# A change to a kernel

A Trainium2 kernel in Tile. Each change is traced through the code before it is run; then its result is given, and at the end why.

## The inputs

From the reference program:

~~~python
D_MODEL = 1024
BATCH = 1
SEQ = 512
DEPTH = 1
CHUNK = 64
CONV_CH = D_MODEL
CONV_WIDTH = 31
SG_WIDTH = D_MODEL
SG_HEADS = 8
SG_HEAD_DIM = SG_WIDTH // SG_HEADS
SG_BLOCK = 128
N_GROUPS = 4
EXPERTS_PER_GROUP = 8
N_EXPERTS = N_GROUPS * EXPERTS_PER_GROUP
TOP_K = 2
D_EXPERT = D_MODEL // 2
EXPERT_BLOCK = 256
IN_COLS = 2 * CONV_CH + 2 * SG_WIDTH + 2 * D_MODEL
EPS = 1e-6
DEPTH_2 = 2
N_META = 16
MIX_WIDTH = D_MODEL
ATTN_WIDTH = MIX_WIDTH // 2
CONV_WIDTH_2 = MIX_WIDTH - ATTN_WIDTH
HEAD_DIM = 64
N_Q_HEADS = ATTN_WIDTH // HEAD_DIM
N_KV_HEADS = 2
GROUP = N_Q_HEADS // N_KV_HEADS
KV_WIDTH = N_KV_HEADS * HEAD_DIM
CONV_GROUPS = 8
CONV_K = 3
WINDOW = 128
BLOCK = 128
LEAD_PAD = BLOCK - N_META
ROPE_THETA = 500000.0
ROT_DIM = HEAD_DIM // 4
D_FF = 4 * D_MODEL
IN_WIDTH = ATTN_WIDTH + 2 * KV_WIDTH + 3 * CONV_WIDTH_2
_drawn_inputs = setup_inputs
def setup_inputs(seed=0):
    out = dict(first_inputs(seed))
    for name, value in second_inputs(seed + 1).items():
        if name != "x":
            out[name + "_2"] = value
    return out
def setup_inputs(seed=0):
    import zlib
    import numpy as np
    out = dict(_drawn_inputs(seed))
    spreads = {}
    factors = {'sg_ln_g': 8.712,
     'b_sg': 18.482,
     'b_router_group': 50.854,
     'b_router_expert': 31.675,
     'sinks_2': 8.0,
     'conv_b': 3.312,
     'conv_ln_g': 5.864,
     'conv_ln_b': 6.898,
     'b_conv_out': 2.813,
     'sg_ln_b': 23.046,
     'b_sg_out': 3.339,
     'b_out': 3.79,
     'norm_ffn_g': 5.009}
    for name, (base, spread) in spreads.items():
        noise = np.random.default_rng([zlib.crc32(name.encode()), seed]).standard_normal(out[name].shape)
        drawn = base * np.exp(spread * noise) if base else spread * noise
        out[name] = __import__('jax').numpy.asarray(drawn.astype(out[name].dtype))
    for name, factor in factors.items():
        out[name] = (out[name] * factor).astype(out[name].dtype)
    return out
~~~

## The kernel

This version passes the check below. Parts that the changes do not touch are left out, as marked.

~~~python
from collections import deque
from contextlib import ExitStack
import numpy as np
import concourse.bacc as _bacc
import concourse.bass as bass
import concourse.tile as tile
from concourse import mybir
from concourse.bass import ds
from concourse.bass_utils import run_bass_kernel_spmd
F32 = mybir.dt.float32
F32R = mybir.dt.float32r
BF16 = mybir.dt.bfloat16
I32 = mybir.dt.int32
AF = mybir.ActivationFunctionType
ALU = mybir.AluOpType
AX = mybir.AxisListType
PSUM = bass.MemoryType.PSUM
D = 1024
KC = 8
T = 512
NT = 4
EPS = 1e-6
TAPS = 31
UNIT = 1024
NE = 32
NSTAT = 2
NHEAVY = 6
# ... lines 28 to 34 stand in the diff
        self.at, n = {}, 0
        for name, w in spec:
            self.at[name] = (n, w)
            n += w
        self.n = n
C1 = Cols([
    ("g_mix", 8), ("b_a1", 8), ("b_a2", 8), ("b_u", 8), ("b_ga", 8), ("b_gb", 8),
    ("conv_b", 8), ("cln_g", 8), ("cln_b", 8), ("b_co", 8), ("b_so", 8), ("b_out", 8),
    ("g_ffn", 8), ("g_fin", 8), ("g_sg", 8), ("conv_w", 8 * TAPS),
])
CS = Cols([
    ("ident", 128), ("tri", 128), ("ii", 64), ("eye32", 32), ("iota64", 64), ("iota128", 128), ("iota32", 32),
    ("g4", 4), ("e8", 8), ("sort", 32), ("cap", 32), ("off", 1), ("pid", 1), ("p64", 1),
])
C2 = Cols([("pre", 8), ("post", 8), ("mpre", 8), ("mpost", 8), ("ag", 4), ("cg", 4), ("cw", 12)])
class Stream:
    def __init__(self, nc, raw, parts, ahead):
        self.nc, self.raw, self.parts, self.ahead = nc, raw, parts, ahead
        self.todo, self.ready, self.split = deque(), deque(), 0
        self.late, self.lag = deque(), False
    def plan(self, *sources):
        self.todo.extend((s, True) for s in sources)
    def plan_raw(self, *sources):
        self.todo.extend((s, False) for s in sources)
    def _emit(self):
        nc = self.nc
        src, cut = self.todo.popleft()
        src = src() if callable(src) else src
        w = self.raw.tile([128, UNIT], F32, tag="raw", name="raw")
        nc.sync.dma_start(w, src)
        if not cut:
            self.ready.append((w, None))
            return
        hi = self.parts.tile([128, UNIT], F32R, tag="whi", name="whi")
        lo = self.parts.tile([128, UNIT], F32R, tag="wlo", name="wlo")
        nc.scalar.activation(hi, w, AF.Copy)
        self.late.append((lo, w, hi))
        if not self.lag:
            self.lower()
        self.ready.append((hi, lo))
        self.split += 1
    def lower(self):
        while self.late:
            lo, w, hi = self.late.popleft()
            self.nc.vector.tensor_tensor(lo, w, hi.bitcast(F32), op=ALU.subtract)
    def begin(self, n, parts):
        src, m = [self.todo.popleft()[0] for _ in range(n)], UNIT // parts
        w = [self.raw.tile([128, UNIT], F32, tag="raw", name="raw") for _ in range(n)]
        for _ in range(n):
            self.ready.append((self.parts.tile([128, UNIT], F32R, tag="whi", name="whi"),
                               self.parts.tile([128, UNIT], F32R, tag="wlo", name="wlo")))
            self.split += 1
        pieces = [(i, slice(j * m, j * m + m)) for j in range(parts) for i in range(n)]
        self.cuts = deque((w[i], self.ready[i], s) for i, s in pieces)
        return [lambda i=i, s=s: self.nc.sync.dma_start(w[i][:, s], src[i][:, s]) for i, s in pieces]
    def cut(self, n):
        for _ in range(n):
            w, (hi, lo), s = self.cuts.popleft()
            self.nc.scalar.activation(hi[:, s], w[:, s], AF.Copy)
            self.nc.vector.tensor_tensor(lo[:, s], w[:, s], hi[:, s].bitcast(F32), op=ALU.subtract)
    def get(self, ahead=None):
        self.prefetch(1 + (self.ahead if ahead is None else ahead))
        u = self.ready.popleft()
        if u[1] is not None:
            self.split -= 1
        return u
    def prefetch(self, n):
        while self.todo and (not self.ready or self.split < n and len(self.ready) - self.split < 6):
            self._emit()
class Kernel:
    def __init__(self, tc, a, dbg=None):
        self.tc, self.nc, self.a, self.dbg = tc, tc.nc, a, dbg or {}
        self.bg = deque()
    def run_bg(self, n):
        while n > 0 and self.bg:
            n -= self.bg.popleft()()
    def split(self, hi, lo, src):
        self.nc.scalar.activation(hi, src, AF.Copy)
        self.nc.vector.tensor_tensor(lo, src, hi.bitcast(F32), op=ALU.subtract)
    def mm3(self, out, whi, wlo, xhi, xlo, first, last):
# ... lines 115 to 177 left out
    def chunk(self, name, dt=F32):
        return self.ck.tile([128, T], dt, tag="ck", bufs=39, name=name)
    def bank(self, name, shape=(128, T)):
        return self.ps.tile(list(shape), F32, tag="bank", bufs=8, name=name)
    def block1(self, x1):
        nc, tc, a, ws = self.nc, self.tc, self.a, self.ws
        chunk, bank, col = self.chunk, self.bank, self.col
# ... lines 185 to 209 left out
        held = []
# ... lines 211 to 234 left out
        with ExitStack() as es:
            rp = es.enter_context(tc.tile_pool(name="rp1", bufs=1, side="right", reuse_waits="tile"))
            def tmp(name, dt=F32):
                return rp.tile([128, T], dt, tag="tmp", bufs=5, name=name)
            def small(name):
                return rp.tile([128, NT], F32, tag="small", bufs=4, name=name)
            act(rp.tile([128, 1], F32, name="soon"), self.eps, AF.Sqrt)
# ... lines 242 to 244 left out
            loads = [lambda c=c: nc.sync.dma_start(x1[c], a["xT"][c]) for c in range(KC)]
# ... lines 246 to 250 left out
            for c in range(KC):
                if c in (0, 4):
                    ws.cut(1)
                hi, lo = chunk("gh", F32R), chunk("gl", F32R)
                act(hi, x1[c], AF.Copy, scale=col("g_mix", c))
# ... lines 256 to 258 left out
                act(sq[c], x1[c], AF.Square)
                stt(lo, x1[c], col("g_mix", c), hi.bitcast(F32), op0=ALU.mult, op1=ALU.subtract)
# ... lines 261 to 266 left out
            rsb = chunk("rsb")
# ... lines 268 to 273 left out
            def rms_rows(diag):
# ... lines 275 to 277 left out
                act(rp.tile([128, 1], F32, name="early"), self.eps, AF.Sigmoid)
                bg.extend((1.3, lambda c=c: normed(c)) for c in range(KC))
                bg.append(first.pop())
            def normed(c):
                n, hl = tmp("xn"), (chunk("xnh", F32R), chunk("xnl", F32R))
                stt(n, x1[c], col("g_mix", c), rsb, op0=ALU.mult, op1=ALU.mult)
# ... lines 284 to 288 left out
            wst = rp.tile([128, 8, 128], F32, name="wst")
            rows = {}
            ones_r = rp.tile([2, 128], F32R, name="ones_r")
            act(ones_r, self.ones[:2], AF.Copy)
            ypad = TAPS - 1
            A, y = [None] * KC, x1
            def padded(name):
                return rp.tile([128, T + ypad], F32, tag="A", bufs=KC, name=name)
            def tap(c, i):
                s = A[c][:, i:i + T]
# ... lines 299 to 348 left out
            def cn_out(c):
                tt(y[c], y[c], state["r"], op=ALU.mult)
                act(y[c], y[c], AF.Silu, bias=col("cln_b", c), scale=col("cln_g", c))
                yn.append((chunk("yh", F32R), chunk("yl", F32R)))
# ... lines 353 to 371 left out
            for c in range(KC):
# ... lines 373 to 401 left out
                if c == 4:
                    for h in range(2):
                        def row(i, n=1):
                            return bass.AP(tensor=a["rows"].tensor, offset=a["rows"].offset + i * D + h * T, ap=[[0, n], [1, T]])
                        rows["v", h] = chunk("bv")[:2], chunk("bvh", F32R)[:2], chunk("bvl", F32R)[:2]
                        nc.gpsimd.dma_start(rows["v", h][0], row(0, 2))
                        for i in (1, 2):
                            rows[i, h] = chunk("sgr")[:2]
# ... lines 410 to 417 left out
            st = rp.tile([128, NT, 2, 6], F32, name="st")
            for h in range(2):
# ... lines 420 to 435 left out
                for t in range(NT):
                    v[t][h] = chunk("v")
# ... lines 438 to 441 left out
            mv = rp.tile([128, NT, 2], F32, name="mv")
# ... lines 443 to 457 left out
            sgb = [chunk("sgb") for _ in range(2)]
# ... lines 459 to 465 left out
            for c in range(KC):
                p = bank("p")
                products([p], xn)
                uc = chunk("u")
# ... lines 470 to 484 left out
            def head(h):
# ... lines 486 to 494 left out
                s[h] = chunk("sh", F32R), chunk("sl", F32R)
                lag(*s[h], sv)
            mixb = []
            def gate_b(c):
                p = bank("p")
                products([p], xn)
                mixb.append(chunk("gb") if c < 6 else padded("gb")[:, :T])
# ... lines 502 to 519 left out
            for c in range(KC):
                p = bank("p")
                products([p], xn)
                ga.append(chunk("ga"))
# ... lines 524 to 528 left out
            def conv_out(c, p):
                stt(ga[c], p, col("b_co", c), ga[c], op0=ALU.add, op1=ALU.mult)
                tt(mixb[c], mixb[c], ga[c], op=ALU.add)
                mix.append((chunk("mh", F32R), chunk("ml", F32R)))
# ... lines 533 to 541 left out
    def mixed(self, x1, mix, rp, rt):
        nc = self.nc
        wr = rp.tile([128, KC, 4 + NE], F32, name="wr")
        nc.sync.dma_start(wr, self.a["wr"])
        x = []
        for c in range(KC):
            x.append(self.chunk("x0"))
            nc.sync.dma_start(x[c], self.a["xT"][c])
        acc, hg = self.chunk("acc"), [None] * KC
        tok = rt.tile([128, NT, D], F32, name="tok")
        pl = [self.bank("pl") for _ in range(NT)]
        def tokens(c):
# ... lines 554 to 556 left out
            p = self.bank("pt")
# ... lines 558 to 565 left out
        for c in range(KC):
# ... lines 567 to 571 left out
            nc.vector.scalar_tensor_tensor(x1[c], p, self.col("b_out", c), x[c], op0=ALU.add, op1=ALU.add)
            hg[c] = self.chunk("hg")
            nc.vector.tensor_scalar(hg[c], x1[c], self.col("g_ffn", c), None, op0=ALU.mult)
            if c == 0:
                nc.scalar.activation(acc, x1[c], AF.Square)
            else:
                sq = self.chunk("sq")
                nc.scalar.activation(sq, x1[c], AF.Square)
                nc.vector.tensor_tensor(acc, acc, sq, op=ALU.add)
                tokens(c - 1)
            if c == KC - 2:
                nc.scalar.activation(rp.tile([128, 1], F32, name="warm"), self.eps, AF.Sqrt)
# ... lines 584 to 590 left out
    def router(self, acc, tok, pl, rp):
        nc, a = self.nc, self.a
        V, tt = nc.vector, nc.vector.tensor_tensor
        def new(name, *shape, dt=F32, pool=None):
            return (pool or rp).tile([128] + list(shape), dt, name=name)
        def keep(name, *shape, dt=F32):
            return new(name, *shape, dt=dt, pool=self.cp)
        def first(name, vals, m, iota, n):
            e = new(name + "_e", NT, n)
            tt(e, vals, m[:, :, None].to_broadcast([128, NT, n]), op=ALU.is_equal)
            io = iota[:, None, :].to_broadcast([128, NT, n])
            tt(e, e, io, op=ALU.mult)
# ... lines 603 to 605 left out
            tt(o, io, i[:, :, None].to_broadcast([128, NT, n]), op=ALU.is_equal)
# ... lines 607 to 616 left out
        for h in range(2):
            for t in range(NT):
                hh[t][h] = self.chunk("hh", F32R)
                nc.scalar.activation(hh[t][h], tok[:, t, h * 512:h * 512 + 512], AF.Copy, scale=r[:, t:t + 1])
        self.hh, self.hl = hh, hl
        def lower(h):
            for t in range(NT):
                hl[t][h] = self.chunk("hl", F32R)
# ... lines 625 to 642 left out
        A = []
# ... lines 644 to 647 left out
        A = [t.rearrange("p t g e -> p t (g e)") for t in A]
# ... lines 649 to 670 left out
        gt = [self.chunk("gt") for _ in range(2)]
# ... lines 672 to 706 left out
        def rows():
# ... lines 708 to 710 left out
            rwT = self.chunk("rwT")
# ... lines 712 to 722 left out
        def keys():
# ... lines 724 to 733 left out
            for i in range(2):
                kd.append(self.chunk("kd"))
                self.diag(kd[i], self.key[i], self.TT)
        def keys_rows(i):
            pb, kb = self.bank("pb"), self.chunk("keyb")
# ... lines 739 to 811 left out
    def setup(self, g):
        blocks, table = self.groups[g], self.rwp if g else self.rw
        nb = len(blocks)
        P = []
        for i in range(2):
            pt = self.chunk("P", F32R)[:, :2 * nb * 128].rearrange("p (t n) -> p t n", t=2)
            for b, ps in enumerate(blocks):
                n = len(ps)
                m = 128 // n
                io = self.cst("iota128", m)
                self.nc.vector.tensor_tensor(
                    pt[:, :, b * 128:b * 128 + 128].rearrange("p t (q j) -> p t q j", q=n),
                    io[:, None, None, :].to_broadcast([128, 2, n, m]),
                    table[:, 2 * i:2 * i + 2, ps[0]:ps[0] + n, None].to_broadcast([128, 2, n, m]), op=ALU.is_equal)
            P += [pt[:, 0], pt[:, 1]]
        self.xg[g] = [[self.chunk("xg", F32R) for _ in range(4)] for _ in blocks]
        self.onehot[g] = P
    def gather(self, g, *cs):
        blocks, P = self.groups[g], self.onehot[g]
        n = 128 * len(blocks)
        pg = [self.bank("pg") for _ in cs]
        for s, src in enumerate((self.hh, self.hl)):
            for p, c in zip(pg, cs):
                for t in range(NT):
                    self.nc.tensor.matmul(p[:, s * n:s * n + n], src[t][c // 4][:, (c % 4) * 128:(c % 4) * 128 + 128],
                                          P[t], start=t == 0, stop=t == NT - 1)
        for p, c in zip(pg, cs):
            for b, ps in enumerate(blocks):
                q = len(ps)
                dst = self.xg[g][b][c // 2].rearrange("p (c q s j) -> p c q s j", c=2, q=q, s=2)[:, c % 2]
                view = p[:, :2 * n].rearrange("p (s b q j) -> p b q s j", s=2, b=len(blocks), q=q)[:, b]
                self.nc.scalar.activation(dst, view, AF.Copy)
    def experts(self, x1, rp, rest):
        nc, ws = self.nc, self.ws
        V, mm = nc.vector, nc.tensor.matmul
        groups, xg, onehot = self.groups, self.xg, self.onehot
        wsl, hs, made = {}, {}, {}
        def setup_weights(g):
            table = self.rwp if g else self.rw
            pw = self.bank("pw")
            for b, ps in enumerate(groups[g]):
                m = 128 // len(ps)
                for q, p in enumerate(ps):
                    for t in range(NT):
                        mm(pw[q * m:q * m + m, b:b + 1], onehot[g][t][:, b * 128 + q * m:b * 128 + q * m + m].bitcast(F32),
                           table[:, t, NE + p:NE + p + 1], start=t == 0, stop=t == NT - 1)
            wsl[g] = rp.tile([128, 2], F32, tag="wsl", bufs=4, name="wsl")
            V.tensor_copy(wsl[g][:, :len(groups[g])], pw[:, :len(groups[g])])
        def gu(g, b, q, fill):
            pg, pu = self.bank("gate"), self.bank("up")
            light = len(groups[g][b]) == 2
            for j in range(8):
                hi, lo = ws.get()
                po = (pg, pu)[j % 2]
                for kk in range(2):
                    c = 2 * (j // 2) + kk
                    xt, s = xg[g][b][c // 2], slice(kk * 512, kk * 512 + 512)
                    if light:
                        xh = xt[:, kk * 256 + q * 128:kk * 256 + q * 128 + 128]
                    else:
                        xh, xl = xt[:, kk * 256:kk * 256 + 128], xt[:, kk * 256 + 128:kk * 256 + 256]
                    mm(po, xh, hi[:, s], start=c == 0, stop=False)
                    mm(po, xh, lo[:, s], start=False, stop=c == KC - 1 and light)
                    if not light:
                        mm(po, xl, hi[:, s], start=False, stop=c == KC - 1)
                fill(j)
            gs, us = self.chunk("gs"), self.chunk("us")
            nc.scalar.activation(gs, pg, AF.Copy)
            V.tensor_copy(us, pu)
            return gs, us
        def hidden(g, b, q, gs, us):
            light = len(groups[g][b]) == 2
            m, eye = (64, self.cst("ii")) if light else (128, self.ident)
            if light:
                t = self.bank("gT")
                pt = [t[:, :256], t[:, 256:]]
            else:
                pt = [self.bank("gT"), self.bank("uT")]
            for src, dst in zip((gs, us), pt):
                for f in range(4):
                    mm(dst[:, f * m:(f + 1) * m], src[:, f * 128:(f + 1) * 128], eye, start=True, stop=True)
            h = hs[g, b, q] = self.chunk("hs")[:, :4 * m]
            nc.scalar.activation(h, pt[0], AF.Silu)
            V.tensor_tensor(h, h, pt[1], op=ALU.mult)
        def to_tokens(g, b):
            ps = groups[g][b]
            base = rp.tile([128, 1], F32, tag="base", bufs=2, name="base")
            V.tensor_scalar(base, self.cst("pid" if len(ps) == 1 else "p64"), float(ps[0] * KEY), None, op0=ALU.add)
            pt = self.chunk("PT", F32R)
            V.tensor_scalar(pt, self.keyb[0], base, None, op0=ALU.is_equal)
            V.scalar_tensor_tensor(pt, self.keyb[1], base, pt.bitcast(F32), op0=ALU.is_equal, op1=ALU.add)
            return pt
        def down(g, b, final):
            n = len(groups[g][b])
            m = 128 // n
            pt = to_tokens(g, b)
            py = [self.bank("y0"), self.bank("y1")]
            for k in range(4):
                w = [ws.get(0 if final else None)[0] for _ in range(n)]
                if final and k == 3:
                    ws.prefetch(LATE)
                for h in range(2):
                    for q in range(n):
                        i = (h + q) % 2
                        mm(py[i][q * m:q * m + m], hs[g, b, q][:, k * m:k * m + m], w[q][:, i * 512:i * 512 + 512],
                           start=k == 0, stop=k == 3)
                slot(n)
            ys, wc = [], wsl[g][:, b:b + 1]
            for h in range(2):
                yh = rp.tile([128, T], F32R, tag="y", bufs=12, name="yh")
                yl = rp.tile([128, T], F32R, tag="y", bufs=12, name="yl")
                nc.scalar.activation(yh, py[h], AF.Copy, scale=wc)
                V.scalar_tensor_tensor(yl, py[h], wc, yh.bitcast(F32), op0=ALU.mult, op1=ALU.subtract)
                ys.append((yh, yl))
            return ys, pt
        def combine(batch, c):
            pc = self.bank("pc")
            last = len(batch) - 1
            for n, (ys, pt) in enumerate(batch):
                yh, yl = ys[c // 4]
                s = slice((c % 4) * 128, (c % 4) * 128 + 128)
                mm(pc, yh[:, s], pt, start=n == 0, stop=False)
                mm(pc, yl[:, s], pt, start=False, stop=n == last)
            V.tensor_tensor(x1[c], x1[c], pc, op=ALU.add)
        class Spread:
            def __init__(self):
                self.pieces, self.left, self.credit = deque(), 1, 0.0
            def put(self, pieces, slots, wait):
                self.pieces.extend(pieces)
                self.left, self.credit, self.wait = slots, 0.0, wait
            def slot(self, n=1):
                if self.pieces:
                    self.left -= n
                    self.wait -= n
                    if self.wait < 0:
                        self.credit += n * len(self.pieces) / max(self.left + n, 1)
                        self.run(int(self.credit + 1e-6))
            def run(self, n):
                for _ in range(min(n, len(self.pieces))):
                    self.credit -= 1
                    self.pieces.popleft()()
        gathers, combines = Spread(), Spread()
        def slot(n=1):
            gathers.slot(n)
            combines.slot(n)
        def later(batch):
            if batch:
                combines.run(99)
                combines.put([lambda c=c: combine(batch, c) for c in range(KC)], 32, 4)
        rest = deque(rest)
        batch, prev = [], None
        steps = self.steps(groups)
        n_gu = 0
        for i, (kind, g, b, q) in enumerate(steps):
            if kind == "down":
                final = i == len(steps) - 1
                if final:
                    later(batch)
                    batch = []
                    combines.run(len(combines.pieces) - 5)
# ... lines 972 to 983 stand in the diff
                if g + 1 < len(groups):
                    self.setup(g + 1)
                    ahead = sum(8 for s in steps[i:] if s[0] == "gu" and s[1] == g)
                    ahead += sum(4 * len(groups[s[1]][s[2]]) for s in steps[i:] if s[0] == "down" and s[1] < g)
                    ahead += sum(4 * len(ps) for ps in groups[g][:-1])
                    gathers.put([lambda g=g, c=c: self.gather(g + 1, c) for c in range(KC)]
                                + [lambda g=g: setup_weights(g + 1)], ahead - 1, 1)
                if n_gu == 1:
                    rest.appendleft(lambda: setup_weights(0))
            def fill(j):
                if j == 1 and prev:
                    hidden(*prev)
                if rest and (n_gu or j in (3, 5, 7)) and j > 1:
                    rest.popleft()()
                slot()
            prev = (g, b, q) + gu(g, b, q, fill)
            n_gu += 1
    def overflow(self, x1, rp):
        nc, tc = self.nc, self.tc
        V, mm = nc.vector, nc.tensor.matmul
        tt, ts, stt = V.tensor_tensor, V.tensor_scalar, V.scalar_tensor_tensor
        ctr = rp.tile([128, 1], F32, name="ctr")
        V.memset(ctr, 0.0)
        n = nc.values_load(self.ntot[0:1, 0:1], min_val=0, max_val=NE + 16)
        with tc.For_i(0, n, 1):
            def new(name, *shape, dt=F32):
                return rp.tile([128] + list(shape), dt, name=name)
            d, m, kk = new("od", NE), new("om", NE), new("ok", NE)
            ts(d, self.oov, ctr, -1.0, op0=ALU.subtract, op1=ALU.mult)
            tt(m, self.nov, d, op=ALU.is_gt)
            stt(m, d, 0.0, m, op0=ALU.is_ge, op1=ALU.mult)
            stt(kk, self.cst("iota32"), float(KEY), self.cst("cap"), op0=ALU.mult, op1=ALU.add)
            stt(kk, d, 128.0, kk, op0=ALU.mult, op1=ALU.add)
            key, ef, ei = new("okey", 1), new("oef", 1), new("oei", 1, dt=I32)
            stt(kk, kk, 1.0, m, op0=ALU.mult, op1=ALU.mult, accum_out=key)
            stt(m, m, 1.0, self.eo, op0=ALU.mult, op1=ALU.mult, accum_out=ef)
            V.tensor_copy(ei, ef)
            ts(ctr, ctr, 1.0, None, op0=ALU.add)
            e = nc.sync.value_load(ei[0:1, 0:1], min_val=0, max_val=NE - 1)
            io = rp.tile([128,128], F32, tag="y", bufs=12, name="oio")
            ts(io, self.cst("iota128"), key, None, op0=ALU.add)
            P, Pw, Pt = self.chunk("oP"), self.chunk("oPw"), self.chunk("oPt")
            for t in range(NT):
                s = slice(t * 128, t * 128 + 128)
                k0, k1 = (self.key[i][:, t:t + 1] for i in range(2))
                w0, w1 = (self.wts[i][:, t:t + 1] for i in range(2))
                ts(P[:, s], io, k0, None, op0=ALU.is_equal)
                stt(P[:, s], io, k1, P[:, s], op0=ALU.is_equal, op1=ALU.add)
                ts(Pw[:, s], io, k0, w0, op0=ALU.is_equal, op1=ALU.mult)
                ts(Pt[:, s], io, k1, w1, op0=ALU.is_equal, op1=ALU.mult)
            tt(Pw, Pw, Pt, op=ALU.add)
            pw = self.bank("pw")
            for t in range(NT):
                mm(pw[:, 0:1], Pw[:, t * 128:t * 128 + 128], self.ones[:, 0:1], start=t == 0, stop=t == NT - 1)
            wc = new("owc", 1)
            V.tensor_copy(wc, pw[:, 0:1])
            xs = []
            for q in range(2):
                p = self.bank("pg")
                for j in range(4):
                    o = p[:, j * 128:j * 128 + 128]
                    for t in range(NT):
                        for i, src in enumerate((self.hh, self.hl)):
                            mm(o, src[t][q][:, j * 128:j * 128 + 128].bitcast(F32), P[:, t * 128:t * 128 + 128],
                               start=t + i == 0, stop=t + i == NT)
                xs.append(self.chunk("ox"))
                V.tensor_copy(xs[q], p)
            pgu = [self.bank("gate"), self.bank("up")]
            def weights(j, h):
                w = self.chunk("ow")
                nc.sync.dma_start(w, self.a["we"][ds(e, 1), j].rearrange("o p n -> (o p) n")[:, h * 512:h * 512 + 512])
                return w
            for j in range(8):
                for h in range(2):
                    c = 2 * (j // 2) + h
                    mm(pgu[j % 2], xs[c // 4][:, (c % 4) * 128:(c % 4) * 128 + 128], weights(j, h),
                       start=c == 0, stop=c == KC - 1)
            gus, pT = [], []
            for i in range(2):
                gus.append(self.chunk("ogu"))
                V.tensor_copy(gus[i], pgu[i])
                pT.append(self.bank("oT"))
                for f in range(4):
                    mm(pT[i][:, f * 128:f * 128 + 128], gus[i][:, f * 128:f * 128 + 128], self.ident, start=True, stop=True)
            hid = self.chunk("oh")
            nc.scalar.activation(hid, pT[0], AF.Silu)
            tt(hid, hid, pT[1], op=ALU.mult)
            py = [self.bank("y0"), self.bank("y1")]
            for k in range(4):
                for h in range(2):
                    mm(py[h], hid[:, k * 128:k * 128 + 128], weights(8 + k, h), start=k == 0, stop=k == 3)
            base = new("obase", 1)
            ts(base, self.cst("pid"), key, None, op0=ALU.add)
            PT = self.chunk("oPT")
            ts(PT, self.keyb[0], base, None, op0=ALU.is_equal)
            stt(PT, self.keyb[1], base, PT, op0=ALU.is_equal, op1=ALU.add)
            ys = [self.chunk("oy") for _ in range(2)]
            for h in range(2):
                ts(ys[h], py[h], wc, None, op0=ALU.mult)
            for c in range(KC):
                pc = self.bank("pc")
                mm(pc, ys[c // 4][:, (c % 4) * 128:(c % 4) * 128 + 128], PT, start=True, stop=True)
                tt(x1[c], x1[c], pc, op=ALU.add)
    NM = 16
    N2 = 528
    MID = 272
    T2 = ([(0, 16), (16, 128), (144, 128)], [(272, 128), (400, 128)])
    def chunk2(self, name, dt=F32):
        return self.c2.tile([128, self.N2], dt, tag="c2", bufs=42, name=name)
    def pair(self, name):
        return self.p2.tile([128, 2, 512], F32, tag="mm", bufs=3, name=name)
    def b2(self, name):
        return self.p2.tile([128, 512], F32, tag="b", bufs=2, name=name)
    def half(self, meta, hf):
        return slice(self.MID, self.N2) if hf else slice(0 if meta else self.NM, self.MID)
    def tiles2(self, meta, hf):
        return self.T2[hf][(0 if meta or hf else 1):]
    def cols2(self, meta):
        return slice(0 if meta else self.NM, self.N2)
    def whole(self, ps, meta):
        if meta:
            n = self.N2 // 2
            return ps[:, :, :n], lambda t: t.rearrange("p (a n) -> p a n", a=2)
# ... lines 1107 to 1181 left out
    class Chain:
        def __init__(self, k, mean, meta, cols=None):
            self.k, self.mean, self.meta, self.cols = k, mean, meta, cols
            self.acc = [k.c2.tile([128, k.MID], F32, tag="acc", bufs=4, name="acc") for _ in range(2)]
# ... lines 1186 to 1191 left out
        def add(self, hf, src):
# ... lines 1193 to 1198 left out
            sq = k.c2.tile([128, k.MID], F32, tag="sq", bufs=2, name="sq")
# ... lines 1200 to 1202 left out
        def stats(self, hf):
# ... lines 1204 to 1206 left out
            pr, r = k.b2("pr"), k.c2.tile([128, 4], F32, tag="r", bufs=6, name="r")
# ... lines 1208 to 1221 left out
        def diag(self, hf, r, tiles):
            k, nc = self.k, self.k.nc
            self.d[hf] = d = k.c2.tile([128, k.MID], F32, tag="d", bufs=2, name="d")
# ... lines 1225 to 1238 left out
        def squares(k, r, meta):
            out, o = [], 0 if meta else 1
            for n in (3 - o, 2):
                t = k.c2.tile([128, 4], F32, tag="pw", bufs=4, name="pw")
# ... lines 1243 to 1246 left out
        def powers(self):
            k, nc = self.k, self.k.nc
            out = []
            for hf in range(2):
# ... lines 1251 to 1253 left out
                t = [k.c2.tile([128, 4], F32, tag="pw", bufs=4, name="pw") for _ in range(2)]
# ... lines 1255 to 1272 left out
    def block2(self, h, out):
# ... lines 1274 to 1294 left out
        of, op = C1.at["g_fin"][0], C2.at["pre"][0]
# ... lines 1296 to 1361 left out
        for l in range(2):
# ... lines 1363 to 1404 left out
            vtok, vmeta = self.chunk2("vtok"), self.c2.tile([128, 128], F32, tag="vm", bufs=1, name="vm")
# ... lines 1406 to 1421 left out
            yA = self.c2.tile([128, 4, N2], F32, tag="yA", bufs=1, name="yA")
            class Tile:
                pass
            def scores(u, j):
                if j == 0:
                    u.S, u.pT = [[None] * 2 for _ in range(2)], {}
                    u.sm = self.c2.tile([128, 4, 4, 2], F32, tag="sm", bufs=3, name="sm")
# ... lines 1429 to 1475 left out
            def tile(t):
                u = Tile()
                u.nq, u.q0 = 128, NM + t * 128
                u.k0 = 0 if t == 0 else u.q0 - 128
                u.ncol = 144 if t == 0 else 256
                u.m0 = 256 - u.ncol
                own = vtok[:, t * 128:t * 128 + 128]
                if t == 0:
                    u.blocks = [(0, NM, vmeta), (NM, 128, own)]
                else:
                    u.blocks = [(0, 128, vtok[:, t * 128 - 128:t * 128]), (128, 128, own)]
                return u
# ... lines 1488 to 1706 left out
    on = (d < 16)[:, None]
# ... lines 1708 to 1730 left out
def pack(i):
# ... lines 1732 to 1735 left out
    cols = lambda v: v.reshape(-1, 128).T
    o = {}
    o["xT"] = np.ascontiguousarray(f("x")[0].T.reshape(KC, 128, T))
# ... lines 1739 to 1769 left out
    o["metaT"] = f("meta_tokens_2").T.reshape(KC, 128, 16)
# ... lines 1771 to 1790 left out
def body(tc, a):
    nc = tc.nc
    with ExitStack() as es:
        k = Kernel(tc, a)
        cp = es.enter_context(tc.tile_pool(name="cp", bufs=1))
        raw = es.enter_context(tc.tile_pool(name="raw", bufs=8))
        parts = es.enter_context(tc.tile_pool(name="parts", bufs=5))
# ... lines 1798 to 1808 left out
        with ExitStack() as e1:
            k.ck = e1.enter_context(tc.tile_pool(name="ck", bufs=1))
            k.ps = e1.enter_context(tc.tile_pool(name="ps", bufs=1, space=PSUM))
            mix = k.block1(x2)
            with tc.tile_pool(name="rs", bufs=1, side="right", reuse_waits="tile") as rs:
                with tc.tile_pool(name="rt", bufs=1, side="right", reuse_waits="tile") as rt:
# ... lines 1815 to 1817 left out
                with tc.tile_pool(name="rp", bufs=1, side="right", reuse_waits="tile") as rp:
                    k.experts(x2, rp, rest)
        k.c2 = es.enter_context(tc.tile_pool(name="c2", bufs=1, reuse_waits="tile"))
        k.p2 = es.enter_context(tc.tile_pool(name="p2", bufs=1, space=PSUM, reuse_waits="tile"))
        k.block2(h, a["out"])
def kernel(**inputs):
# ... lines 1824 to 1826 left out
    a["out"] = nc.dram_tensor("out_0", [KC, 128, T], F32, kind="ExternalOutput").ap()
# ... lines 1828 to 1830 left out
    return np.ascontiguousarray(r.results[0]["out_0"].reshape(D, T).T)[None]
~~~

## The check

Each version is built for the chip and then run in the instruction-level simulator with its race detector on. The run must end, and the outputs must be finite and agree with the reference within bounds. A version can fail by a data race, a semaphore race, a deadlock, NaN or inf, wrong values, a read of memory that it has not written, or a refusal by the build. The simulator fills memory that was never written with NaN and refuses most reads of bytes that still belong to an earlier tile. Tile gives a tile its slot at its first write; tiles of one tag take their slots in the order in which the code first writes them, while other ready work may be reordered; a deadlock over slots is found when the kernel is built. The race detector takes semaphore waits and drains, with what follows from them, as order. Queue order serves between TensorE's matmuls and transposes, except in the row-tile case below; on another engine it does not order a compute instruction's write after an earlier compute instruction's read, whatever the distance. It also counts as data races, when nothing orders them, two engines on one PSUM bank and 32-partition quadrant, reads included; two matmuls from different row tiles of one tiling mode into one bank and quadrant; and two Pool instructions in which different Q7 cores both read or both write the same 16 partitions, the cores being counted from each operand's start partition. A wait on an engine's compute instruction covers its earlier compute instructions. Most reads of SBUF or PSUM bytes last written under another tensor's name are refused, padding included.

## Change 1, to the kernel above

~~~diff
--- before.py
+++ after.py
@@ -28,7 +28,7 @@
 KEY = 1024
 EARLY = 3
 STEP = 0.66
-LATE = 2
+LATE = 4
 LOWER = 3
 class Cols:
     def __init__(self, spec):
@@ -972,12 +972,14 @@
                     hidden(*prev)
                     combines.run(len(combines.pieces) - 3)
                 batch.append(down(g, b, final))
+                if final:
+                    combines.run(99)
+                    self.overflow(x1, rp)
                 if len(batch) == 2 or final:
                     later(batch)
                     batch = []
                 if final:
                     combines.run(99)
-                    self.overflow(x1, rp)
                 continue
             if n_gu == 1 or n_gu > 1 and b == q == 0:
                 gathers.run(99)
~~~

### Trace

1. The hunks, in order.
   - Hunk 1: `LATE = 2` becomes `LATE = 4`. Its printed use is `ws.prefetch(LATE)` in `down`, touching tags `raw` (8 slots), `whi` and `wlo` (5 each).
   - Hunk 2: after the last `down`, `combines.run(99)` and then `self.overflow(x1, rp)` run before `later(batch)`. It touches `x1`, tags `y` (12), `ck` (39), `bank` (8), and the loop.
   - Hunk 2, end: the later `overflow` call goes; its `combines.run(99)` stays.

2. `LATE`, by hand. `prefetch` emits while `self.split < n`. In the last `down`, each get is `ws.get(0)`, so `prefetch(1)` keeps one split unit ahead at most where it has to emit. At k = 3 the call now raises `split` up to 4, using four `whi`, four `wlo` and four `raw` slots. The last down itself holds one or two raw units, so raw use is about 6 of 8. Can five parts slots run out? The gate-up units are all consumed before this `down`, so their slots become free. Four of five fit.

3. Can block 2 then overfill the parts? `get` calls `prefetch(1 + ahead)`, which emits only below that count and then pops one. Starting from four ready rather than two adds nothing above the larger of four and the usual level, and units are popped in the order they were written. The block 2 gets are left out, as is the plan order; the printed emission rule leaves no cycle. `lo` is written at once unless `self.lag` is set; lines that set it are left out, and the amount prefetched does not alter that rule.

4. Are the prefetched parts safe across the dynamic loop? The loop body reads weights into `self.chunk("ow")` and never writes `raw`, `whi` or `wlo`. The four units stay allocated until block 2 reads them. Closed by `w = self.chunk("ow")`.

5. The batch at the last step. The earlier block does `later(batch)`, sets `batch = []`, and runs all but 5 pieces; slots inside `down` may run more. `batch.append(down(...))` then makes one entry. The new `combines.run(99)` drains the old pieces, so the old batch's `y` tiles have had their last readers emitted. Then the loop runs. Then `later(batch)` finds no pieces, puts eight, and the kept `combines.run(99)` runs c = 0 through 7. Each combine happens once. With one entry, `last = 0`: the yh matmul has `start=True, stop=False`, the yl matmul `start=False, stop=True`. That is one proper group in its own bank.

6. Slots of `y` while the last batch is pending. The last `down` holds 2 x 2 = 4 tiles. An old batch holds at most 8, all with readers already emitted. `io` is one more tile, `[128,128]` in tag `y`. Does its wait depend on the combine emitted after the loop? The twelve slots less four live leave eight, whose readers precede the loop. So `io` needs no slot of the last batch and no cycle forms. Had the old pieces not been drained, 8 + 4 would fill the tag; the new `combines.run(99)` closes that.

7. Slots of `ck`. The one new resident across the loop is `pt`, from `self.chunk("PT", F32R)`. The printed tiles the loop must keep are `hh` (8), `hl` (8) and `keyb` (2), so 19 with `pt`, leaving 20 for whatever unprinted lines retain. The loop writes 3 + 2 + 16 + 2 + 1 + 8 + 1 + 2 = 35 tiles, yet each `ow` dies at its matmul, and P, Pw and Pt die before the down half. A handful are live at once. One less slot does not close a cycle on the printed counts.

8. PSUM. `py` of the last `down` is evacuated into `yh` and `yl` inside `down`, before the loop. The held batch has only SBUF tiles, so all eight banks are available to the loop as before. The later `pc` tiles are new allocations after it.

9. Data order on `x1`. Loop: `tt(x1[c], x1[c], pc, op=ALU.add)`; combine: the same add on VectorE. Both are read-modify-write of one tile, so Tile's access tracking puts waits between them. First, middle and last trip add different terms, and addition in another order changes only rounding. With n = 0 the loop adds nothing and the combine still runs. Does the loop read anything the combine writes? It reads `hh`, `hl`, keys and `wts`, never `x1` as routing input. Closed.

10. Do `yh`, `yl` and `pt` survive the trips? `base` uses tag `base`, the loop's is a separate `obase`, and `wc` is copied from `pw` under `owc`. None rewrites the held batch.

11. Forecast: no fault found. The riskiest new access is the combine's read of `ys` and `pt` after the loop, with `io` sharing tag `y`; the added `combines.run(99)` before `overflow` closes it by freeing eight slots first. The remaining doubt is the unprinted `ck` residents and block 2 stream use. The version should pass.

Verdict before the run: it passes the check (chance of passing: 87 in 100).

### Result

The version deadlocked.

~~~text
DeadlockException: Deadlock detected!
Tile oP_9602 (needed by I-9564, BassTileLoopBlock from kernel.py::1010) is waiting for a slot of tag 'ck' of pool 'ck' (bufs=39); only 19 of that tag's slots are held (by PT_9473, hh_3400, hh_3402, hh_3404, hh_3406, hh_3408, hh_3410, hh_3412, hh_3414, hl_3538, hl_3540, hl_3542, hl_3544, hl_3546, hl_3548, hl_3550, hl_3552, keyb_3985, keyb_4025), but this control-flow block can't start until as many are free as its body uses.
If the tiles on a line above must be live at the same time, raise bufs= for their tag or give some of them another tag.
  line 1830, in kernel: with tile.TileContext(nc) as tc:
~~~

## Trying a fix

The message says that the loop block of `overflow` cannot start: of tag `ck` (39 slots) 19 are held, and the block wants all its slots free before it begins. Eight `hh`, eight `hl` and two `keyb` make 18, all read by the loop; the nineteenth is `PT_9473`, written in the last `down`. The 20 left are too few; without `PT`, 21 are free, as in the version that passes. Step 7 weighed live tiles one by one and missed that the block claims its slots at once. Moving `self.overflow(x1, rp)` before `later(batch)` set it off: `PT` is released only by combines after the loop. A repair must keep `PT` out of `ck` until the loop has ended. Building it there costs no space, whereas more `bufs` might enlarge what the body uses.

~~~diff
--- before.py
+++ after.py
@@ -905,5 +905,5 @@
             n = len(groups[g][b])
             m = 128 // n
-            pt = to_tokens(g, b)
+            pt = None if final else to_tokens(g, b)
             py = [self.bank("y0"), self.bank("y1")]
             for k in range(4):
@@ -976,4 +976,5 @@
                     combines.run(99)
                     self.overflow(x1, rp)
+                    batch[0] = batch[0][0], to_tokens(g, b)
                 if len(batch) == 2 or final:
                     later(batch)
~~~

At the loop `ck` again holds only the 18 tiles that the body reads, so 21 slots are free. `PT` is first written after the loop's `ck` tiles, and `keyb` merely lives a little longer. The batch has one entry there, so `batch[0]` is the right one. In tag `y` four tiles stay held and the loop writes one of twelve. The remaining risk is a second fault in left-out lines, likely around the four prefetched units. Chance of passing: 86 in 100.

The patched version passed the check.

The run confirms that keeping `PT` out of `ck` until the loop has ended removes the deadlock, and it shows no second fault behind it; the patched version was not run on a chip. The patch cures the fault. It keeps the new order and `LATE = 4`, and gives up building the last `PT` ahead of the loop. The try's "must" was too strict: with `self.overflow(x1, rp)` back behind the last combines, as before the change, `PT` would be released before the loop. Tag `y` in pool `rp` may be another place for that tile.

## Why change 1 failed

The rule comes from the message: a control-flow block takes the slots of a tag as one demand at its start, not tile by tile. The loop could start only once `PT` was released, and the last reader of `PT` stood behind the loop, so the wait closed on itself. Before the change every combine preceded the loop. Likely the body's need was all the slots left by the tiles it reads itself; the message does not print its need.

On a chip. The build stops while the instructions are being ordered, so no program exists and nothing reaches a chip.

The trace in hindsight. Step 7 went wrong. It found the right resident, `PT`, and its counts of held, left and written tiles were correct. It then closed with "A handful are live at once. One less slot does not close a cycle on the printed counts."

That assumed that a loop block takes slots one by one as its tiles come and go. The 24 `ow` loads depend only on `e`, so nothing in the data keeps them to a handful. By the order of the tag the first 16 follow the first writes of `ox` and the last 8 follow that of `oh`, but within that they can be ordered ahead of their matmuls into whatever slots are available. With 35 tiles for 21 slots, a tile that the body never reads and that outlives the loop was the thing to test. The code showed it: once `to_tokens` has built it, `pt` is read only in `combine`, which the change put after `overflow`.

The message lists no resident beyond the step's own, so its allowance for unprinted ones was empty. Step 11 ranked tag `y` as the main risk and left `ck` as a remaining doubt. Step 6's finding that `io` gets a slot of tag `y` holds: the patched version leaves that tag as it was and passes. Its "8 + 4 would fill the tag" is an overcount, and so is step 11's "freeing eight slots first". Step 5 left out `combines.run(len(combines.pieces) - 3)`, which stands before the last `down`. After it at most the pieces c = 5 to 7 are left, and these read only `ys[1]` of each entry. So at most four old tiles could have stayed beside the four new ones, and eight do not fill twelve slots.

To carry over. When a change leaves one more tile live across a control-flow block, such as a dynamic loop moved ahead of the tile's last reader, count the slots of every tag the block's body writes as a reservation made at its entry, against all tiles that stay live across it. If the body writes more tiles than the tag has slots to spare, one extra tile held across it can be enough to deadlock.
